# A change to a kernel

A Trainium2 kernel in raw Bass. Each change is traced through the code before it is run; then its result is given, and at the end why.

## The inputs

From the reference program:

~~~python
D_MODEL = 1024
BATCH = 1
SEQ = 1024
DEPTH = 2
N_A_LAYERS = DEPTH // 2
N_B_LAYERS = DEPTH - N_A_LAYERS
HG_HEADS = 8
HG_DK = 128
HG_DV = D_MODEL // HG_HEADS
HG_KEY_WIDTH = HG_HEADS * HG_DK
HG_VAL_WIDTH = HG_HEADS * HG_DV
HG_CHUNK = 64
SWA_Q_HEADS = 16
SWA_KV_HEADS = 4
SWA_GROUP = SWA_Q_HEADS // SWA_KV_HEADS
SWA_HEAD_DIM = 64
SWA_WIDTH = SWA_Q_HEADS * SWA_HEAD_DIM
SWA_KV_WIDTH = SWA_KV_HEADS * SWA_HEAD_DIM
WINDOW = 128
SWA_BLOCK = WINDOW
MEM_TOKENS = 256
MEM_HEADS = 4
MEM_HEAD_DIM = 128
MEM_WIDTH = MEM_HEADS * MEM_HEAD_DIM
ROPE_THETA = 10000.0
NORM_EPS = 1e-6
A_IN_SPLITS = (HG_KEY_WIDTH, HG_KEY_WIDTH, HG_VAL_WIDTH, HG_VAL_WIDTH, MEM_WIDTH, MEM_WIDTH)
B_IN_SPLITS = (SWA_WIDTH, SWA_WIDTH, MEM_WIDTH, MEM_WIDTH)
A_IN_WIDTH = sum(A_IN_SPLITS)
B_IN_WIDTH = sum(B_IN_SPLITS)
A_OUT_WIDTH = HG_VAL_WIDTH + MEM_WIDTH
B_OUT_WIDTH = SWA_WIDTH + MEM_WIDTH
kernel_name = "yoco_hgrn2_swa_sink_memory_trunk"
_drawn_inputs = setup_inputs
def setup_inputs(seed: int = 0) -> dict:
    key = jax.random.key(seed)
    ks = jax.random.split(key, 20)
    def nrm(k, shape, scale):
        return jax.random.normal(k, shape, jnp.float32) * scale
    x = nrm(ks[0], (BATCH, SEQ, D_MODEL), 1.0)
    mem = nrm(ks[1], (BATCH, MEM_TOKENS, D_MODEL), 1.0)
    offsets = jax.random.randint(ks[2], (BATCH, 1), 0, 4096, dtype=jnp.int32)
    positions = offsets + jnp.arange(SEQ, dtype=jnp.int32)[None, :]
    return {
        "x": x,
        "mem": mem,
        "positions": positions,
        "pre_norm_g": 1.0 + nrm(ks[3], (DEPTH, D_MODEL), 0.02),
        "post_norm_g": 1.0 + nrm(ks[4], (DEPTH, D_MODEL), 0.02),
        "mem_norm_g": 1.0 + nrm(ks[5], (DEPTH, D_MODEL), 0.02),
        "w_mem_kv": nrm(ks[6], (DEPTH, D_MODEL, 2 * MEM_WIDTH), D_MODEL ** -0.5),
        "a_w_in": nrm(ks[7], (N_A_LAYERS, D_MODEL, A_IN_WIDTH), D_MODEL ** -0.5),
        "a_lb_logits": nrm(ks[8], (N_A_LAYERS + 1, HG_KEY_WIDTH), 0.5),
        "a_out_norm_g": 1.0 + nrm(ks[9], (N_A_LAYERS, HG_VAL_WIDTH), 0.02),
        "a_w_out": nrm(ks[10], (N_A_LAYERS, A_OUT_WIDTH, D_MODEL), A_OUT_WIDTH ** -0.5),
        "kv_norm_g": 1.0 + nrm(ks[11], (D_MODEL,), 0.02),
        "w_kv_shared": nrm(ks[12], (D_MODEL, 2 * SWA_KV_WIDTH), D_MODEL ** -0.5),
        "b_w_in": nrm(ks[13], (N_B_LAYERS, D_MODEL, B_IN_WIDTH), D_MODEL ** -0.5),
        "b_sinks": nrm(ks[14], (N_B_LAYERS, SWA_Q_HEADS), 0.5),
        "b_w_out": nrm(ks[15], (N_B_LAYERS, B_OUT_WIDTH, D_MODEL), B_OUT_WIDTH ** -0.5),
    }
def setup_inputs(seed=0):
    import zlib
    import numpy as np
    out = dict(_drawn_inputs(seed))
    spreads = {}
    factors = {'mem_norm_g': 7.435, 'a_out_norm_g': 10.677, 'kv_norm_g': 17.197, 'b_sinks': 48.527}
    for name, (base, spread) in spreads.items():
        noise = np.random.default_rng([zlib.crc32(name.encode()), seed]).standard_normal(out[name].shape)
        drawn = base * np.exp(spread * noise) if base else spread * noise
        out[name] = __import__('jax').numpy.asarray(drawn.astype(out[name].dtype))
    for name, factor in factors.items():
        out[name] = (out[name] * factor).astype(out[name].dtype)
    return out
~~~

## The kernel

This version passes the check below. Parts that the changes do not touch are left out, as marked.

~~~python
from contextlib import ExitStack
import numpy as np
import concourse.bass as bass
from concourse import mybir
F32 = mybir.dt.float32
F32R = mybir.dt.float32r
I32 = mybir.dt.int32
U8 = mybir.dt.uint8
ACT = mybir.ActivationFunctionType
ALU = mybir.AluOpType
AX = mybir.AxisListType
P = 128
D = 1024
T = 1024
KB = D // P
HALF = 512
HEADS = 8
CH = T // P
LEVELS = 7
MT = 256
MH = 4
EB = 12
GROUPS = 4
DH = 64
EPS = 1e-6
BIG = float(2.0 ** 62)
MEM_SCALE = float(P) ** -0.5
SWA_SCALE = float(DH) ** -0.5
NEG = -1e38
PI = float(np.pi)
N_H = 0
N_AM = N_H + 4 * HEADS
N_AO = N_AM + 4 * MH
N_K = N_AO + KB
N_S = N_K + 4
# ... lines 36 to 42 stand in the diff
        self.n = base + 4 * stage + i
        self.before = base // 2 + 2 * stage + i // 2
def wait(eng, semaphore, value):
    if not (isinstance(value, int) and value <= 0):
        eng.wait_ge(semaphore, value)
def build(nc, x, mem, positions, pre_g, post_g, mem_g, w_mem, a_w_in, lb_logits, out_g, a_w_out, kv_g,
          w_kv, b_w_in, sinks, b_w_out, c_ident, c_level, c_window, c_freq, h_dram, k_dram, out):
    ctx = ExitStack()
    with ctx:
        def sem(name):
            return ctx.enter_context(nc.semaphore(name))
        def psum(name, shape, dt=F32):
            return ctx.enter_context(nc.psum_tensor(name, shape, dt))
        place = [-(-nc.sbuf_base // 64) * 64]
        def sb(name, shape, dt=F32, at=None):
            size = int(np.prod(shape[1:])) * (1 if dt == U8 else 4)
            if at is None:
                at = place[0]
                place[0] += -(-size // 64) * 64
            return nc.alloc_sbuf_tensor_at(name, shape, dt, offset=at)
        X = sb("X", [P, 16, T], F32R)
        O = sb("O", [P, EB, T])
        w_raw = sb("w_raw", [P, 2, EB, P])
        w_hi = sb("w_hi", [P, 2, EB, P], F32R)
        w_lo = sb("w_lo", [P, 2, EB, P], F32R)
        ident = sb("ident", [P, P])
        ones = sb("ones", [P, P])
        r2_at = place[0]
        level_mask = sb("level_mask", [P, LEVELS, HALF], U8)
        ST = sb("ST", [P, 2, P])
        R2 = sb("R2", [P, T], at=r2_at)
        assert r2_at + 4 * T <= place[0]
# ... lines 75 to 87 left out
        EL = sb("EL", [P, CH])
# ... lines 89 to 95 left out
        ROW = 4 * T
        def ar(name, row, shape, dt=F32):
            return sb(name, shape, dt, at=arena + int(row * ROW))
        CUM = ar("CUM", 0, [P, T])
        KK = ar("KK", 1, [P, T])
        Q = ar("Q", 2, [P, 2, T])
        E2 = ar("E2", 4, [P, 2, T])
        KH = ar("KH", 6, [P, 2, T])
        QH = ar("QH", 8, [P, 2, HALF])
        PT = ar("PT", 9, [P, T])
        TV = ar("TV", 10, [P, T])
        SQ = ar("SQ", 11, [P, HALF])
        RN = ar("RN", 11.5, [P, HALF])
        XS = E2
        RB0 = PT
        MHI = ar("MHI", 0, [P, KB, MT], F32R)
        MLO = ar("MLO", 2, [P, KB, MT], F32R)
        MP = ar("MP", 4, [P, 2, 2, MT])
        PTM = ar("PTM", 5, [P, 2, T])
        MS = [ar("MS0", 5, [P, KB, MT]), ar("MS1", 4, [P, KB, MT])]
        MSQ = [ar("MSQ0", 8, [P, 2, MT]), ar("MSQ1", 9.5, [P, 2, MT])]
        MQ = ar("MQ", 7, [P, T])
        MT1 = ar("MT1", 8, [P, T])
        KM = ar("KM", 9, [P, MT])
        TVM = ar("TVM", 9.25, [P, MT])
        VM = ar("VM", 9.5, [P, 2, P])
        RBM = [q[:, 0, :] for q in MSQ]
        ROPE_AT = 10
        rope_c = ar("rope_c", ROPE_AT, [P, T])
        rope_s = ar("rope_s", ROPE_AT + 1, [P, T])
        assert arena + (ROPE_AT + 2) * ROW <= nc.sbuf_usable_end, (arena, nc.sbuf_usable_end)
        OLO = ar("OLO", 0, [P, 8, T], F32R)
        HR = ar("HR", 0, [P, KB, T])
        RB = ar("RB", 8, [P, T])
        KST = ar("KST", 0, [P, 2, T])
        KP = ar("KP", 2, [P, 2, T])
        VALL = ar("VALL", 4, [P, CH, 2 * P])
        VG = ar("VG", 6, [P, CH, DH])
        QR = ar("QR", 6.5, [P, 2, T])
        PTS = ar("PTS", 8.5, [P, 2, 4, P])
        LMF = O[:, 8:12, :].rearrange("p a t -> p (a t)")[:, 0:LEVELS * HALF].rearrange("p (l t) -> p l t", l=LEVELS)
        T1 = O[:, 8, :]
        T2 = O[:, 9, :]
        VN = O[:, 10, :]
        KDT = O[:, 11, :]
        RA = O[:, 9, :]
# ... lines 142 to 148 stand in the diff
        MB = psum("MB", [P, HALF])
        SCF = SC[:, :, :].rearrange("p a t -> p (a t)")
        s_const = sem("s_const")
        s_x_in = [sem(f"s_x_in{e}") for e in range(KB)]
        s_memset = sem("s_memset")
        s_w_in = [sem("s_w_in0"), sem("s_w_in1")]
        s_w_scaled = sem("s_w_scaled")
        s_whi = sem("s_whi")
        s_wlo = sem("s_wlo")
        s_whi_x = sem("s_whi_x")
        s_wlo_x = sem("s_wlo_x")
        s_mm = sem("s_mm")
        s_lb = sem("s_lb")
        s_level = sem("s_level")
        s_lbd = sem("s_lbd")
        s_xsq = sem("s_xsq")
        s_xss = sem("s_xss")
        s_rb0 = sem("s_rb0")
        s_xs = sem("s_xs")
        s_xhi = sem("s_xhi")
        s_xlo = sem("s_xlo")
        s_h_out = [sem("s_h_out0"), sem("s_h_out1")]
        s_sg = sem("s_sg")
        s_clamp = sem("s_clamp")
        s_silu = sem("s_silu")
        s_k = sem("s_k")
        s_cum = sem("s_cum")
        s_tv = sem("s_tv")
        s_vT = sem("s_vT")
        s_vn = sem("s_vn")
# ... lines 179 to 269 left out
        s_spT = sem("s_spT")
# ... lines 271 to 284 left out
        def _(sp):
            for e in range(KB):
                sp.dma_start(O[:, e, :], x[:, e, :]).then_inc(s_x_in[e], 16)
            for dst, src in (
                (ident[:, :], c_ident), (window[:, :], c_window), (freq[:, :], c_freq),
# ... lines 290 to 333 left out
            def residual(layer, src, dst, stored):
# ... lines 335 to 337 left out
                for j in range(KB):
                    wait_row(sp, layer, j)
                    sp.dma_start(dst[:, j, :], O[:, j, :]).then_inc(stored[j % 2], 16)
# ... lines 341 to 343 left out
            with sp.Fori(0, GROUPS) as g:
                for i in range(4):
                    at = g * 2 + i % 2
                    load(Tile(N_S, g, i), part(b_w_in, at + KB if i < 2 else at))
# ... lines 348 to 355 left out
        def _(pe):
# ... lines 357 to 394 left out
            def hgrn_units(r):
                def v_turn(part):
                    def unit():
# ... lines 398 to 401 left out
                        for c in range(4):
                            at = (4 * part + c) * P
                            mm = nc.tensor.transpose(MB[:, c * P:(c + 1) * P], TV[:, at:at + P], ident[:, :])
# ... lines 405 to 418 left out
                def level(l):
                    def unit():
# ... lines 421 to 425 left out
                        for c in range(CH):
# ... lines 427 to 430 left out
                def kd_turn(part):
                    def unit():
# ... lines 433 to 437 left out
                        for c in range(4):
                            at = (4 * part + c) * P
                            mm = nc.tensor.transpose(MB[:, c * P:(c + 1) * P], E2[:, 0, at:at + P], ident[:, :])
                        mm.then_inc(s_kdT, 1)
                    return unit
                def chunk(c):
                    def unit():
# ... lines 445 to 454 left out
                        if c > 0:
                            pe.wait_ge(s_st, (CH - 1) * r + c)
# ... lines 457 to 460 left out
                        if c < CH - 1:
# ... lines 462 to 515 left out
            def mem_units(layer, m, last=False):
                r = MH * layer + m
                def v_turn():
                    pe.wait_ge(s_tvm, r + 1)
                    for a in range(2):
                        mm = nc.tensor.transpose(MB[:, a * P:(a + 1) * P], TVM[:, a * P:(a + 1) * P], ident[:, :])
                    mm.then_inc(s_vmT, 1)
                def scores(j):
                    def unit():
                        if j == 0:
                            pe.wait_ge(s_km, r + 1)
                            pe.wait_ge(s_mq, r + 1)
                        if j >= 2:
                            pe.wait_ge(s_mexp, 4 * r + j - 1)
                        for a in range(2):
                            at = (2 * j + a) * P
                            mm = nc.tensor.matmul(SC[:, j % 2, a * MT:(a + 1) * MT], MQ[:, at:at + P], KM[:, :],
                                                  start=True, stop=True)
                        mm.then_inc(s_msc, 1)
                    return unit
                def turn(j):
                    def unit():
# ... lines 538 to 542 left out
                        for b in range(2):
                            for a in range(2):
                                mm = nc.tensor.transpose(MB[:, (2 * b + a) * P:(2 * b + a + 1) * P],
                                                         MP[:, j % 2, a, b * P:(b + 1) * P], ident[:, :])
# ... lines 547 to 558 left out
                s, t, v = scores, turn, values
# ... lines 560 to 582 left out
            def out_phase(base, layer):
# ... lines 584 to 602 left out
                for half in range(2):
                    nc.tensor.matmul(SC[:, half, :], ones[:, :], O[:, 10, half * HALF:(half + 1) * HALF],
                                     start=True, stop=False)
                pe.wait_ge(s_ysq, KB * (layer + 1))
                for half in range(2):
                    mm = nc.tensor.matmul(SC[:, half, :], ones[:, :], O[:, 9, half * HALF:(half + 1) * HALF],
# ... lines 609 to 612 left out
            def row_ready(j):
# ... lines 614 to 616 left out
                for half in range(2):
                    mm = nc.tensor.matmul(SC[:, half, :], ones[:, :], O[:, 8 + j % 2, half * HALF:(half + 1) * HALF],
# ... lines 619 to 627 left out
            tile(Tile(N_K, 0, 3))
            for i in range(2):
                pe.wait_ge(s_tvs, i + 1)
                for part in range(2):
                    if i or part:
                        pe.wait_ge(s_vs, 2 * i + part)
                    for c in range(4):
                        at = (4 * part + c) * P
                        mm = nc.tensor.transpose(MB[:, c * P:(c + 1) * P], T1[:, at:at + P] if i == 0 else RA[:, at:at + P],
                                                 ident[:, :])
                    mm.then_inc(s_vsT, 1)
            def swa_units(r, begin=SWA_ROUNDS):
                def scores(b):
                    def unit():
                        if b == 0:
                            pe.wait_ge(s_kp, 16 * 4 * (r + 1))
                            pe.wait_ge(s_rot, 2 + 2 * r + 2)
                        for p in range(2):
                            if b:
                                pe.wait_ge(s_msk, 16 * r + 2 * b + p - 1)
                            lo = P if b == 0 else 0
                            sc = SC[:, p, :].rearrange("q (h k) -> q h k", h=2)
                            mm = nc.tensor.matmul(sc[:, :, lo:2 * P], QR[:, p, b * P:(b + 1) * P],
                                                  KP[:, :, (b - 1) * P + lo:(b + 1) * P], start=True, stop=True)
                            mm.then_inc(s_sc, 1)
                    return unit
                def turn(b, k):
                    def unit():
                        pe.wait_ge(s_spn, CH * r + b + 1)
                        if b:
# ... lines 658 to 664 stand in the diff
                    def unit():
                        pe.wait_ge(s_spt, 15 * r + 2 * b + 1)
                        if b == 0:
                            pe.wait_ge(s_vg, r + 1)
                        else:
                            pe.wait_ge(s_so, CH * r + b)
                        blocks = (1,) if b == 0 else (0, 1)
                        for odd in range(2):
                            for k in blocks:
                                heads = PTS[:, k, odd:4:2, :]
                                mm = nc.tensor.matmul(OB[odd * DH:(odd + 1) * DH, 0:2 * P],
                                                      VG[:, b - 1 + k, :], heads, start=(k == blocks[0]), stop=(k == 1))
                        mm.then_inc(s_spv, 1)
                    return unit
                steps = [{}, {}, {}, {}]
                def put(k, unit):
# ... lines 681 to 692 stand in the diff
            def swa_stage(g, units):
                tiles = [Tile(N_S, g, i) for i in range(4)]
                pe.wait_ge(s_rot, 2 + 2 * g - 1) if not (isinstance(g, int) and g == 0) else pe.wait_ge(s_tvs, 1)
                tile(tiles[0], units[0])
                pe.wait_ge(s_rot, 2 + 2 * g) if not (isinstance(g, int) and g == 0) else pe.wait_ge(s_tvs, 2)
                tile(tiles[1], units[1])
                pe.wait_ge(s_sgate, 2 * g + 1)
                tile(tiles[2], units[2])
                pe.wait_ge(s_sgate, 2 * g + 2)
                tile(tiles[3], units[3])
            swa_stage(0, (None,) * 4)
            with pe.Fori(1, GROUPS) as g:
                swa_stage(g, swa_units(g - 1))
            u = swa_units(GROUPS - 1, SWA_LAST_ROUNDS)
            pe.wait_ge(s_rot, 2 + 2 * GROUPS - 1)
            tile(Tile(N_BM, 0, 0), u[0])
            pe.wait_ge(s_rot, 2 + 2 * GROUPS)
            tile(Tile(N_BM, 0, 1), u[1])
            for e in range(KB):
                mem_sum(1, e)()
            alone(u[2:])
            mem_phase(N_BM, 1)
            out_phase(N_BO, 1)
        @block.scalar
        def _(act):
            A = nc.scalar.activation
            def w_high(t, scaled=None, rows=slice(0, KB), extra=False):
                act.wait_ge(s_w_in[t.slot], 16 * (t.before + 1))
                if scaled is not None:
                    act.wait_ge(s_w_scaled, scaled)
                wait(act, s_mm, t.n - 1)
                A(w_hi[:, t.slot, rows, :], w_raw[:, t.slot, rows, :], ACT.Copy).then_inc(s_whi_x if extra else s_whi, 1)
# ... lines 725 to 731 left out
            for e in range(KB):
# ... lines 733 to 735 left out
                A(KH[:, e % 2, :], O[:, e, :], ACT.Square).then_inc(s_xsq, 1)
            act.wait_ge(s_lbd, 1)
            A(lbt[:, :, :], lb2[:, :, :], ACT.Exp).then_inc(s_lb, 1)
            w_high(Tile(N_H, 0, 0))
# ... lines 740 to 747 left out
            def hgrn_steps(r):
# ... lines 749 to 760 left out
                def q_decay():
                    act.wait_ge(s_hat, LEVELS * r + 6)
                    A(E2[:, 1, :], CUM[:, :], ACT.Exp).then_inc(s_dec, 1)
                    A(EL[:, :], CUM[:, P - 1:T:P], ACT.Exp).then_inc(s_el, 1)
# ... lines 765 to 813 left out
            def head_stage(h, project, attend):
# ... lines 815 to 820 left out
                w_high(tiles[1])
# ... lines 822 to 828 left out
                w_high(tiles[2])
# ... lines 830 to 851 left out
                w_high(tiles[3])
# ... lines 853 to 864 left out
                if project:
                    w_high(Tile(N_H, h + 1, 0))
# ... lines 867 to 885 left out
            def mem_attend(layer, m):
# ... lines 887 to 890 left out
                def exps(j):
                    act.wait_ge(s_mneg, 4 * r + j + 1)
                    for a in range(2):
                        e = A(MP[:, j % 2, a, :], SC[:, j % 2, a * MT:(a + 1) * MT], ACT.Exp, scale=MEM_SCALE,
                              bias=sm_neg[:, j % 2, a:a + 1], accum_out=sm_den[:, j % 2, a:a + 1])
                    e.then_inc(s_mexp, 1)
# ... lines 897 to 899 left out
                return v_copy, exps, p_copy
            def mem_stage(base, layer, m, project, attend, gain, last=False):
                r = MH * layer + m
                if attend:
                    v_copy, exps, p_copy = mem_attend(layer, m - 1)
                    act.wait_ge(s_mm, Tile(base, m, 0).n)
                    A(TVM[:, :], Z[:, 1, 0:MT], ACT.Copy).then_inc(s_tvm, 1)
                if project and attend:
                    w_high(Tile(base, m, 1), 20 + 2 * m + 2 if gain else None)
                if attend:
                    v_copy()
                    exps(0)
                    exps(1)
                    p_copy(0)
                    exps(2)
                    p_copy(1)
                    exps(3)
                    p_copy(2)
                    p_copy(3)
                if project and attend:
                    w_high(Tile(base, m, 2))
# ... lines 921 to 925 left out
                if project:
                    if attend:
                        w_high(Tile(base, m, 3))
# ... lines 929 to 931 left out
                    if gain and not last:
                        w_high(Tile(base, m + 1, 0), 20 + 2 * m + 3)
                    else:
                        w_high(Tile(base, m + 1, 0))
# ... lines 936 to 945 left out
            def out_phase(base, layer):
                v_copy, exps, p_copy = mem_attend(layer, MH - 1)
                def split(*rows):
                    for e in rows:
                        A(X[:, e, :], O[:, e, :], ACT.Copy).then_inc(s_ohi, 1)
# ... lines 951 to 954 left out
                else:
                    act.wait_ge(s_so, CH * GROUPS)
                w_high(Tile(base, 0, 0), rows=slice(KB, EB), extra=True)
                v_copy()
                split(0, 1, 2)
                exps(0)
                exps(1)
# ... lines 962 to 964 left out
                exps(2)
                p_copy(1)
                split(5)
                exps(3)
# ... lines 969 to 973 left out
                def one(s, i, last=False):
                    t = Tile(base, s, i)
                    j = 4 * s + i
                    if not last:
                        w_high(Tile(base, s, i + 1) if i < 3 else Tile(base, s + 1, 0), rows=slice(0, EB))
                    elif layer == 0:
                        w_high(Tile(N_K, 0, 0), 1)
# ... lines 981 to 983 left out
                    A(O[:, 8 + i % 2, :], Z[:, i % 2, :], ACT.Square).then_inc(s_ysq, 1)
                    A(O[:, j, :], Z[:, i % 2, :], ACT.Copy, scale=post_col[:, layer, j:j + 1]).then_inc(s_y, 1)
# ... lines 986 to 989 left out
                    one(1, i, last=(i == 3))
                    if layer == 0 and i == 0:
                        act.wait_ge(s_rtg, 1)
                        A(rope_s[:, :], rope_s[:, :], ACT.Sin)
                        A(rope_c[:, :], rope_c[:, :], ACT.Sin).then_inc(s_rope, 1)
                        nc.scalar.preload_act_table_set("natural_log_exp_and_others")
                act.wait_ge(s_yss, layer + 1)
                A(RB[:, :], SCF, ACT.Ln, scale=1.0 / D, bias=eps_c[:, :])\
                    .then_inc(s_rbl, 1)
                act.wait_ge(s_rbl, layer + 1)
                A(RB[:, :], RB[:, :], ACT.Exp, scale=-0.5).then_inc(s_rb, 1)
            mem_phase(N_AM, 0)
            out_phase(N_AO, 0)
            w_high(Tile(N_K, 0, 1), 2)
            for j in range(KB):
                wait_row(act, 0, j)
                A(X[:, j, :], O[:, j, :], ACT.Copy).then_inc(s_xhi, 1)
                if j >= 2:
                    act.wait_ge(s_hss, j - 1)
                A(O[:, 8 + j % 2, :], O[:, j, :], ACT.Square).then_inc(s_hsq, 1)
            act.wait_ge(s_hss, KB)
            A(R2[:, :], SCF, ACT.Ln, scale=1.0 / D, bias=eps_c[:, :]).then_inc(s_rb2l, 1)
            act.wait_ge(s_rb2l, 1)
            A(R2[:, :], R2[:, :], ACT.Exp, scale=-0.5).then_inc(s_rb2, 1)
            w_high(Tile(N_K, 0, 2), 3)
            w_high(Tile(N_K, 0, 3), 4)
            w_high(Tile(N_S, 0, 0), 5)
            for i in range(2):
                for part in range(2):
                    act.wait_ge(s_vsT, 2 * i + part + 1)
                    A(VALL[:, 4 * part:4 * part + 4, i * P:(i + 1) * P], MB[:, :], ACT.Copy).then_inc(s_vs, 1)
# ... lines 1021 to 1027 stand in the diff
                          accum_out=sm_den[:, b % 2, h:h + 1])
                    A(sm_snk[:, b % 2, :], sm_snk[:, b % 2, :], ACT.Exp).then_inc(s_sexp, 1)
                def p_copy(b, k):
                    act.wait_ge(s_spT, 15 * r + (2 * b + k if b else 1))
                    if b:
                        act.wait_ge(s_spv, CH * r + b)
                    A(PTS[:, k, :, :], MB[:, :], ACT.Copy).then_inc(s_spt, 1)
                return exps, p_copy
            def swa_stage(g, project, attend):
                tiles = [Tile(N_S, g, i) for i in range(4)]
                if attend:
                    exps, p_copy = swa_attend(g - 1)
                def rounds(i0, i1):
                    for i in range(i0, i1):
                        copies(i)
                        if i < CH:
                            exps(i)
                def copies(i, halves=(0, 1)):
                    for k in halves:
                        if i > 2 or (i == 2 and k == 1):
                            p_copy(i - 2, k)
                def gate(i, step):
                    if step == 0:
                        act.wait_ge(s_zs, 2 * g + i + 1)
                        wait(act, s_sgate, 2 * g + i)
                        A(T1, Z[:, i, :], ACT.Exp, scale=-1.0).then_inc(s_ssg, 1)
                    else:
                        act.wait_ge(s_sclamp, 2 * g + i + 1)
                        A(T1, T1, ACT.Ln, bias=1.0).then_inc(s_ssg, 1)
                        act.wait_ge(s_ssg, 6 * g + 3 * i + 2)
                        A(T1, T1, ACT.Exp, scale=-1.0).then_inc(s_ssg, 1)
# ... lines 1059 to 1091 stand in the diff
                if attend:
                    exps(5)
                    rounds(6, 7)
                    if not project:
                        w_high(tiles[3])
                        mem_squares(1)
                        mem_inverse(1)
                    copies(7)
                if project:
                    w_high(Tile(N_S, g + 1, 0), scaled + 5)
                if attend:
                    exps(7)
                    rounds(CH, CH + 2)
                if project:
                    if isinstance(g, int) and g == 0:
                        act.wait_ge(s_vs, 4)
                    else:
                        act.wait_ge(s_spv, CH * g)
                    A(VG[:, :, :], VALL[:, :, bass.ds(g * DH, DH)], ACT.Copy).then_inc(s_vg, 1)
            swa_stage(0, True, False)
            with act.Fori(1, GROUPS) as g:
                swa_stage(g, True, True)
            swa_stage(GROUPS, False, True)
            mem_phase(N_BM, 1)
            out_phase(N_BO, 1)
        @block.vector
        def _(dve):
            TT = nc.vector.tensor_tensor
            STT = nc.vector.scalar_tensor_tensor
            TS = nc.vector.tensor_scalar
            def w_low(t, rows=slice(0, KB), extra=False):
                dve.wait_ge(s_whi_x if extra else s_whi, (1 + (t.n > N_AO)) if extra else t.n + 1)
                TT(w_lo[:, t.slot, rows, :], w_raw[:, t.slot, rows, :], w_hi[:, t.slot, rows, :].bitcast(F32),
                   ALU.subtract).then_inc(s_wlo_x if extra else s_wlo, 1)
            nc.vector.memset(ones[:, :], 1.0).then_inc(s_memset, 1)
            nc.vector.memset(eps_c[:, :], EPS).then_inc(s_memset, 1)
            dve.wait_ge(s_const, 16 * (N_CONST - 1))
            nc.vector.tensor_copy(level_mask[:, :, :], LMF).then_inc(s_level, 1)
            TT(lb[:, :], lb2[:, 0, :], lb2[:, 1, :], ALU.max).then_inc(s_memset, 1)
            dve.wait_ge(s_memset, 3)
            TT(lb2[:, :, :], lb2[:, :, :], bc(lb[:, :], 2), ALU.subtract).then_inc(s_lbd, 1)
            dve.wait_ge(s_lb, 1)
            TT(lb[:, :], lbt[:, 0, :], lbt[:, 1, :], ALU.add).then_inc(s_lbd, 1)
            dve.wait_ge(s_lbd, 2)
            nc.vector.reciprocal(lb[:, :], lb[:, :]).then_inc(s_lbd, 1)
# ... lines 1137 to 1141 left out
            for e in range(KB + 1):
                if 2 <= e < KB:
                    dve.wait_ge(s_xlo, e - 1)
                if e < KB:
                    STT(XS[:, e % 2, :], O[:, e, :], pre_col[:, 0, e:e + 1], RB0[:, :], ALU.mult, ALU.mult)\
# ... lines 1147 to 1154 left out
            def hgrn_steps(r):
                def dif(l):
# ... lines 1157 to 1163 left out
                    TT(e, c, c[:, :, half - 1:half].to_broadcast([P, T // (2 * half), 2 * half]), ALU.subtract)\
                        .then_inc(s_dif, 1)
                def dif_end():
                    dve.wait_ge(s_hat, LEVELS * r + LEVELS)
                    c = CUM[:, :].rearrange("p (n b) -> p n b", b=P)
                    TT(E2[:, 0, :].rearrange("p (n b) -> p n b", b=P), c[:, :, P - 1:P].to_broadcast([P, CH, P]), c,
                       ALU.subtract).then_inc(s_dif, 1)
                def diagonal(part):
                    dve.wait_ge(s_diag, 2 * r + part + 1)
                    TT(PT[:, part * HALF:(part + 1) * HALF].rearrange("p (c t) -> p c t", c=4),
                       SC[:, part, :].rearrange("p (c t) -> p c t", c=4), bc(ident[:, :], 4), ALU.mult)\
# ... lines 1175 to 1187 left out
                def state(c):
                    dve.wait_ge(s_stm, (CH - 1) * r + c + 1)
# ... lines 1190 to 1192 left out
                    else:
                        dve.wait_ge(s_el, r + 1)
                        dve.wait_ge(s_st, (CH - 1) * r + c)
                        i = STT(ST[:, (c + 1) % 2, :], ST[:, c % 2, :], EL[:, c:c + 1], st, ALU.mult, ALU.add)
                    i.then_inc(s_st, 1)
                def gate(part):
                    o = O[:, bass.ds(r, 1), part * HALF:(part + 1) * HALF]
# ... lines 1200 to 1202 left out
            def mem_gate(layer):
                r = MH * layer
                dve.wait_ge(s_msg, 3 * r + 3)
                TT(O[:, 8, :], Z[:, 0, :], T1, ALU.mult).then_inc(s_mgate, 1)
            def head_stage(h, project, attend):
# ... lines 1208 to 1238 left out
                if project:
                    clamp(T1, s_sg, 10 * h + 4, s_clamp)
                    dve.wait_ge(s_sg, 10 * h + 6)
                    TT(O[:, bass.ds(h, 1), :], Z[:, 1:2, :], T1.unsqueeze(1), ALU.mult).then_inc(s_silu, 1)
# ... lines 1243 to 1261 left out
                if project:
                    dve.wait_ge(s_sg, 10 * h + 10)
                    for c in range(CH):
# ... lines 1265 to 1286 left out
            def mem_attend(layer, m):
# ... lines 1288 to 1301 left out
                def gate(half):
                    dve.wait_ge(s_mpv, 2 * r + half + 1)
                    o = O[:, bass.ds(m + 8, 1), half * HALF:(half + 1) * HALF]
                    TT(o, OB[:, :].unsqueeze(1), o, ALU.mult).then_inc(s_mo, 1)
                return maximum, normalise, gate
            def mem_stage(base, layer, m, project, attend):
# ... lines 1308 to 1321 left out
                if project and attend:
# ... lines 1323 to 1328 left out
                    TT(O[:, bass.ds(m + 8, 1), :], Z[:, 0:1, :], MT1[:, :].unsqueeze(1), ALU.mult).then_inc(s_mgate, 1)
# ... lines 1330 to 1377 left out
            def out_phase(base, layer):
                maximum, normalise, gate = mem_attend(layer, MH - 1)
                def split(*rows):
                    for e in rows:
                        dve.wait_ge(s_ohi, EB * layer + e + 1)
                        lo = X[:, 12 + e, :] if e < 4 else OLO[:, e - 4, :]
                        TT(lo, O[:, e, :], X[:, e, :].bitcast(F32), ALU.subtract).then_inc(s_olo, 1)
# ... lines 1385 to 1411 left out
                for i, j in enumerate(DVE_ROWS[layer]):
                    dve.wait_ge(s_hr[j], 16 * (layer + 1))
                    TT(O[:, j, :], O[:, j, :], RB[:, :], ALU.mult).then_inc(s_yn, 1)
                    dve.wait_ge(s_yn, layer * len(DVE_ROWS[0]) + i + 1)
                    TT(O[:, j, :], O[:, j, :], HR[:, j, :], ALU.add).then_inc(s_h, 1)
                    if layer == 0:
                        until = max(0, j - 1) if i + 1 < len(DVE_ROWS[0]) else KB
                        for e in range(low, until):
                            dve.wait_ge(s_xhi, KB + e + 1)
                            TT(X[:, 8 + e, :], O[:, e, :], X[:, e, :].bitcast(F32), ALU.subtract).then_inc(s_xlo, 1)
                        low = until
            mem_phase(N_AM, 0)
            out_phase(N_AO, 0)
            w_low(Tile(N_K, 0, 1))
            dve.wait_ge(s_rope, 1)
            dve.wait_ge(s_rb2, 1)
            TT(rope_c[:, :], rope_c[:, :], R2[:, :], ALU.mult).then_inc(s_rt, 1)
            TT(rope_s[:, :], rope_s[:, :], R2[:, :], ALU.mult).then_inc(s_rt, 1)
            dve.wait_ge(s_rt, 18)
            def rotate(slot, before, to, ra):
                z = Z[:, slot, :]
                wait(dve, s_rot, before)
                TT(ra, z, rope_c[:, :], ALU.mult).then_inc(s_ra, 1)
                TT(z, z, rope_s[:, :], ALU.mult).then_inc(s_ra, 1)
                dve.wait_ge(s_ra, 2 * (before + 1))
                TT(to[0:64, :], ra[0:64, :], Z[64:128, slot, :], ALU.subtract)
                TT(to[64:128, :], ra[64:128, :], Z[0:64, slot, :], ALU.add).then_inc(s_rot, 1)
            for i in range(2):
                w_low(Tile(N_K, 0, i + 2))
                dve.wait_ge(s_mm, N_K + i + 1)
                rotate(i, i, KST[:, i, :], RA)
            for i, to in enumerate((T1, RA)):
                dve.wait_ge(s_mm, N_K + 3 + i)
                if i:
                    dve.wait_ge(s_rot, 2)
                TT(to, Z[:, i, :], R2[:, :], ALU.mult).then_inc(s_tvs, 1)
                if i == 0:
                    w_low(Tile(N_S, 0, 0))
            for stored in s_h_out:
                dve.wait_ge(stored, 16 * KB // 2)
# ... lines 1452 to 1460 stand in the diff
                           bc(window[:, lo:], 2), ALU.add).then_inc(s_msk, 1)
                    dve.wait_ge(s_msk, 16 * r + 2 * b + 2)
                    nc.vector.tensor_reduce(sm_max[:, b % 2, :], sm[:, :, lo:], AX.X, ALU.max).then_inc(s_smax, 1)
                    dve.wait_ge(s_smax, CH * r + b + 1)
                    sink = sink_b[:, bass.ds(4 * r, 4)]
                    STT(sm_max[:, b % 2, :], sm_max[:, b % 2, :], SWA_SCALE, sink, ALU.mult, ALU.max).then_inc(s_sm, 1)
                    dve.wait_ge(s_sm, 2 * (CH * r + b) + 1)
                    TT(sm_snk[:, b % 2, :], sink, sm_max[:, b % 2, :], ALU.subtract).then_inc(s_sm, 1)
# ... lines 1469 to 1475 stand in the diff
                    nc.vector.reciprocal(sm_inv[:, b % 2, :], sm_den[:, b % 2, :]).then_inc(s_sinv, 1)
                    dve.wait_ge(s_sinv, CH * r + b + 1)
                    for h in range(4):
                        i = TS(sm[:, h, lo:], sm[:, h, lo:], sm_inv[:, b % 2, h:h + 1], None, ALU.mult)
                    i.then_inc(s_spn, 1)
                def gate(b):
                    dve.wait_ge(s_spv, CH * r + b + 1)
                    o = O[:, bass.ds(2 * r, 2), b * P:(b + 1) * P]
                    TT(o, OB[:, 0:2 * P].rearrange("p (a t) -> p a t", a=2), o,
                       ALU.mult).then_inc(s_so, 1)
                return mask, normalise, gate
# ... lines 1487 to 1498 stand in the diff
                    dve.wait_ge(s_mm, Tile(N_S, g, i).n + 1)
                    TT(Z[:, i, :], Z[:, i, :], R2[:, :], ALU.mult).then_inc(s_zs if project else s_mz, 1)
                def silu(i):
                    dve.wait_ge(s_ssg, 6 * g + 3 * i + 3)
                    TT(O[:, bass.ds(2 * g + i, 1), :], Z[:, i:i + 1, :], T1.unsqueeze(1), ALU.mult).then_inc(s_sgate, 1)
                if attend:
# ... lines 1505 to 1550 stand in the diff
            swa_stage(GROUPS, False, True)
            mem_phase(N_BM, 1)
            out_phase(N_BO, 1)
        @block.gpsimd
        def _(pool):
            GT = nc.gpsimd.tensor_tensor
            pool.wait_ge(s_xss, KB)
            nc.gpsimd.memset(KH[:, :, :], 0.0).then_inc(s_kz, 1)
            pool.wait_ge(s_kz, 1)
            def hgrn(r):
                q1 = Q[:, bass.ds(r % 2, 1), :].rearrange("p a t -> p (a t)")
                pool.wait_ge(s_silu, 2 * r + 1)
                for l in range(LEVELS):
                    half = 1 << l
                    def halves(ap):
                        return ap.rearrange("p (n f i) -> p n f i", f=2, i=half)
                    e = halves(E2[:, l % 2, :])
                    pool.wait_ge(s_dec, 9 * r + l + 1)
                    if l >= 2:
                        pool.wait_ge(s_lev, LEVELS * r + l - 1)
                    GT(halves(KH[:, l % 2, :])[:, :, 0, :], halves(KK[:, :])[:, :, 0, :], e[:, :, 0, :], ALU.mult)
                    GT(QH[:, l % 2, :].rearrange("p (n i) -> p n i", i=half), halves(q1)[:, :, 1, :], e[:, :, 1, :],
                       ALU.mult).then_inc(s_hat, 1)
                pool.wait_ge(s_dec, 9 * r + 8)
                pool.wait_ge(s_diag, 2 * r + 2)
                pool.wait_ge(s_hat, LEVELS * (r + 1))
                GT(q1, q1, E2[:, 1, :], ALU.mult).then_inc(s_qc, 1)
                pool.wait_ge(s_dec, 9 * r + 9)
                GT(E2[:, 0, :], KK[:, :], E2[:, 0, :], ALU.mult).then_inc(s_kd, 1)
                for part in range(2):
                    o = O[:, bass.ds(r, 1), part * HALF:(part + 1) * HALF]
# ... lines 1582 to 1587 left out
            def out_phase(layer):
                acc = O[:, 10, :]
                for j in range(KB - 1):
                    pool.wait_ge(s_ysq, KB * layer + j + 1)
                    if j == 0:
                        nc.gpsimd.tensor_copy(acc, O[:, 8, :]).then_inc(s_acc, 1)
                    else:
                        pool.wait_ge(s_acc, (KB - 1) * layer + j)
                        GT(acc, acc, O[:, 8 + j % 2, :], ALU.add).then_inc(s_acc, 1)
# ... lines 1597 to 1600 left out
                for i, j in enumerate(POOL_ROWS[layer]):
                    pool.wait_ge(s_hr[j], 16 * (layer + 1))
                    GT(O[:, j, :], O[:, j, :], RB[:, :], ALU.mult).then_inc(s_yp, 1)
                    pool.wait_ge(s_yp, layer * len(POOL_ROWS[0]) + i + 1)
                    GT(O[:, j, :], O[:, j, :], HR[:, j, :], ALU.add).then_inc(s_hp, 1)
# ... lines 1606 to 1610 left out
            pool.dma_start(RTI[:, :], positions.to_broadcast([P, T])).then_inc(s_pos, 16)
# ... lines 1612 to 1614 left out
            scale(Tile(N_S, 0, 0), pre_col[:, 1, :])
# ... lines 1616 to 1624 left out
            def swa(g, first=False):
                for i in range(1, 4):
                    scale(Tile(N_S, g, i), pre_col[:, 1, :])
                scale(Tile(N_S, g + 1, 0), pre_col[:, 1, :])
# ... lines 1629 to 1646 left out
def constants():
    ident = np.eye(P, dtype=np.float32)
    s = np.arange(P)[:, None]
    level = np.zeros((P, LEVELS, CH, P // 2), np.float32)
# ... lines 1651 to 1659 left out
    return {"c_ident": ident, "c_level": level.reshape(P, LEVELS, HALF), "c_window": window, "c_freq": freq}
# ... lines 1661 to 1667 left out
def _features(a):
    return a.T.reshape(-1, P, a.shape[0]).transpose(1, 0, 2)
# ... lines 1670 to 1682 left out
def kernel(**inputs):
# ... lines 1684 to 1691 left out
    args.append(nc.dram_tensor("h_scratch", (P, KB, T), F32, kind="Internal").ap())
    args.append(nc.dram_tensor("k_scratch", (GROUPS, 2, DH // 2, T), F32, kind="Internal").ap())
    args.append(nc.dram_tensor("out_0", (P, KB, T), F32, kind="ExternalOutput").ap())
    build(nc, *args)
    r = run(nc, [arrays], core_ids=[0])
    return np.ascontiguousarray(r.results[0]["out_0"].transpose(2, 1, 0).reshape(1, T, D))
~~~

## The check

Each version is built for the chip and then run in the instruction-level simulator with its race detector on. The run must end, and the outputs must be finite and agree with the reference within bounds. A version can fail by a data race, a semaphore race, a deadlock, NaN or inf, wrong values, a read of memory that it has not written, or a refusal by the build. The simulator fills memory that was never written with NaN and refuses most reads of bytes that still belong to an earlier tile.

## Change 1, to the kernel above

~~~diff
--- before.py
+++ after.py
@@ -36,7 +36,7 @@
 N_BM = N_S + 4 * GROUPS
 N_BO = N_BM + 4 * MH
 SWA_ROUNDS = (3, 6, 9, 12, 15, 18, 21, 23, 26, 29)
-SWA_LAST_ROUNDS = (3, 5, 6, 8, 9, 11, 12, 16, 18, 20)
+SWA_LAST_ROUNDS = (3, 4, 6, 7, 9, 10, 12, 13, 16, 18)
 class Tile:
     def __init__(self, base, stage, i):
         self.slot = i % 2
@@ -142,7 +142,7 @@
         MX = O[:, 9, :].rearrange("p (a t) -> p a t", a=2)
         RTI = ar("RTI", 9, [P, T], I32)
         RTK = ar("RTK", 9, [P, T])
-        SM = O[:, 10:12, :]
+        SM = [O[:, 10, :], O[:, 11, :], ar("SM2", 0, [P, T])]
         Z = psum("Z", [P, 2, T])
         SC = psum("SC", [P, 2, HALF])
         OB = psum("OB", [P, HALF])
@@ -658,7 +658,7 @@
                             pe.wait_ge(s_spt, 15 * r + 2 * b - 1 + k)
                         for h in range(4):
                             mm = nc.tensor.transpose(MB[:, h * P:(h + 1) * P],
-                                                     SM[:, b % 2, (2 * h + k) * P:(2 * h + k + 1) * P], ident[:, :])
+                                                     SM[b % 3][:, (2 * h + k) * P:(2 * h + k + 1) * P], ident[:, :])
                         mm.then_inc(s_spT, 1)
                     return unit
                 def values(b):
@@ -681,12 +681,12 @@
                     steps[k // KB].setdefault(k % KB, []).append(unit)
                 for i, k in enumerate(begin):
                     b = i - 2
+                    if i < CH:
+                        put(k, scores(i))
                     if b > 0:
                         put(k, turn(b, 0))
                     if b >= 0:
                         put(k + 1, turn(b, 1))
-                    if i < CH:
-                        put(k + 1, scores(i))
                     if b >= 0:
                         put(min(k + 2, 4 * KB - 1), values(b))
                 return steps
@@ -1021,7 +1021,7 @@
             def swa_attend(r):
                 def exps(b):
                     lo = P if b == 0 else 0
-                    sm = SM[:, b % 2, :].rearrange("p (h k) -> p h k", h=4)
+                    sm = SM[b % 3].rearrange("p (h k) -> p h k", h=4)
                     act.wait_ge(s_sneg, CH * r + b + 1)
                     for h in range(4):
                         A(sm[:, h, lo:], sm[:, h, lo:], ACT.Exp, scale=SWA_SCALE, bias=sm_neg[:, b % 2, h:h + 1],
@@ -1059,33 +1059,25 @@
                 scaled = 4 + 4 * g
                 w_high(tiles[1], scaled + 2)
                 if attend:
-                    rounds(0, 1)
+                    rounds(0, 2)
                 w_high(tiles[2], scaled + 3 if project else None)
                 if project:
                     gate(0, 0)
                 else:
                     gate_step(1, 0)
                 if attend:
-                    exps(1)
-                    copies(2)
+                    rounds(2, 3)
                 if project:
                     gate(0, 1)
                 else:
                     gate_step(1, 1)
                     gate_step(1, 2)
                 if attend:
-                    copies(3, (0,))
-                    exps(2)
-                    copies(3, (1,))
-                    exps(3)
+                    rounds(3, 5)
                 if project:
                     w_high(tiles[3], scaled + 4)
-                if attend:
-                    copies(4)
-                if project:
                     gate(1, 0)
                 if attend:
-                    exps(4)
                     copies(5)
                 if project:
                     gate(1, 1)
@@ -1452,9 +1444,9 @@
             def swa_attend(r):
                 def mask(b):
                     lo = P if b == 0 else 0
-                    sm = SM[:, b % 2, :].rearrange("p (h k) -> p h k", h=4)
-                    if b >= 2:
-                        dve.wait_ge(s_spT, 15 * r + 2 * (b - 2) + 1)
+                    sm = SM[b % 3].rearrange("p (h k) -> p h k", h=4)
+                    if b >= 3:
+                        dve.wait_ge(s_spT, 15 * r + 2 * (b - 3) + 1)
                     for p in range(2):
                         dve.wait_ge(s_sc, 16 * r + 2 * b + p + 1)
                         TT(sm[:, 2 * p:2 * p + 2, lo:], SC[:, p, :].rearrange("p (h k) -> p h k", h=2)[:, :, lo:],
@@ -1469,7 +1461,7 @@
                     TS(sm_neg[:, b % 2, :], sm_max[:, b % 2, :], -1.0, None, ALU.mult).then_inc(s_sneg, 1)
                 def normalise(b):
                     lo = P if b == 0 else 0
-                    sm = SM[:, b % 2, :].rearrange("p (h k) -> p h k", h=4)
+                    sm = SM[b % 3].rearrange("p (h k) -> p h k", h=4)
                     dve.wait_ge(s_sexp, CH * r + b + 1)
                     TT(sm_den[:, b % 2, :], sm_den[:, b % 2, :], sm_snk[:, b % 2, :], ALU.add).then_inc(s_sden, 1)
                     dve.wait_ge(s_sden, CH * r + b + 1)
@@ -1487,12 +1479,11 @@
             def swa_stage(g, project, attend):
                 if attend:
                     mask, normalise, gate = swa_attend(g - 1)
-                def begin(i):
+                def round_(i):
+                    if attend and i < CH:
+                        mask(i)
                     if attend and 1 <= i <= CH:
                         normalise(i - 1)
-                def end(i):
-                    if attend and i < CH:
-                        mask(i)
                     if attend and i >= 2:
                         gate(i - 2)
                 def scale(i):
@@ -1505,46 +1496,38 @@
                     dve.wait_ge(s_mm, Tile(N_S, g, 0).n)
                     rotate(1, 2 + 2 * (g - 1) + 1, QR[:, 1, :], RA)
                 w_low(Tile(N_S, g, 1))
-                end(0)
-                begin(1)
+                round_(0)
+                round_(1)
                 w_low(Tile(N_S, g, 2))
                 scale(0)
-                end(1)
+                round_(2)
                 if project:
                     clamp(T1, s_ssg, 6 * g + 1, s_sclamp)
                 else:
                     clamp(T1, s_msg, 3 * MH + 1, s_mclamp)
-                begin(2)
-                end(2)
+                round_(3)
                 if project:
                     silu(0)
                 else:
                     mem_gate(1)
-                begin(3)
-                end(3)
-                begin(4)
+                round_(4)
                 if project:
                     w_low(Tile(N_S, g, 3))
                     scale(1)
-                end(4)
-                if project:
                     clamp(T1, s_ssg, 6 * g + 4, s_sclamp)
-                begin(5)
-                end(5)
+                round_(5)
                 if project:
                     silu(1)
-                for i in range(6, CH):
-                    begin(i)
-                    end(i)
+                round_(6)
+                round_(7)
                 w_low(Tile(N_S, g + 1, 0) if project else Tile(N_S, g, 3))
-                begin(CH)
-                end(CH)
+                round_(CH)
                 if project:
                     dve.wait_ge(s_mm, Tile(N_S, g, 2).n + 1)
                     rotate(0, 2 + 2 * g, QR[:, 0, :], RA)
                 else:
                     mem_prepare(1)
-                end(CH + 1)
+                round_(CH + 1)
             swa_stage(0, True, False)
             with dve.Fori(1, GROUPS) as g:
                 swa_stage(g, True, True)
~~~

### Trace

1. The hunks in order:
- `SWA_LAST_ROUNDS` moves the start slots of the last group's rounds.
- `SM` becomes three buffers: `O[:, 10]`, `O[:, 11]` and new `SM2` at arena row 0, one row of 4096 bytes.
- The PE `turn` reads `SM[b % 3]`.
- The put order changes: `scores(i)` goes at `k`, before `turn`, instead of at `k + 1`.
- ACT `exps` uses `SM[b % 3]`. ACT `swa_stage` regroups its rounds.
- DVE `mask` and `normalise` use `SM[b % 3]`, and the reuse wait moves to `b - 3`.
- DVE `round_` does mask, normalise(i-1), gate(i-2). Its order against clamps, silu, scales and `w_low` is regrouped.

2. Reuse of SM. Turns per group count 1 for b=0 and 2 for each later b, so block b is finished at 15r + 2b + 1. `mask(3)` waits 15r+1 (block 0, slot 0), and `mask(7)` waits 15r+9 (block 4, slot 1). Both are exact. At a group change, `mask(0)` overwrites slot 0, last held by block 6. It waits for `s_sc` of the new group, whose matmul follows all old turns on the PE. The Trainium skill's TensorE page has MATMULs complete in program order, so that closes.

3. Who else owns row 0? `KST[:, 0, :]` covers exactly those bytes. The first write to SM2 is `mask(2)`, behind `s_sc`, behind `pe.wait_ge(s_kp, ...)`. The KP load must follow the K store through DRAM, but the Pool lines that order these are left out. `MHI` also covers row 0, later. SM2's last block is 5, and DVE passes `gate(6)` (values 6, later than turn 5 on the PE) before `mem_prepare(1)`. The printed part shows no conflict. VALL (4-6), KP (2-4), VG, QR and PTS lie elsewhere. SM2 lies inside the arena that the assert already bounds, so no space is added.

4. The small tiles remain `b % 2`. `mask(i)` now precedes `normalise(i-1)`. Does `mask(2)` overwrite `sm_snk[0]` before its reader? `normalise(0)` ran in round 1 and waited on `s_sden`, so the read is done. `sm_neg[0]` was read by `exps(0)`, and `normalise(0)` waited `s_sexp`. `exps(2)` writes `sm_den[0]` after `s_sneg` of block 2, which follows `normalise(0)`. This closes.

5. SC banks: `scores(b)` half p waits `s_msk` at 16r+2b+p-1. For b=1, p=0 that is 16r+1, meaning mask(0) half 0 has read bank 0. This is correct for an earlier `scores` too.

6. The ordinary group, `SWA_ROUNDS` = (3,6,9,...). Tile 0 has scores 0 at 3 and scores 1 at 6. Tile 1 has scores 2 at 9, turn(0,1) at 10, values 0 at 11, scores 3 and turn(1,0) at 12, turn(1,1) at 13, values 1 at 14, and scores 4 and turn(2,0) at 15. ACT does exps 0 and 1, `w_high(tiles[2])`, `gate(0,0)`, p_copy(0,1), exps 2, `gate(0,1)`, then rounds 3 and 4. `p_copy(2,1)` in `rounds(3, 5)` needs turn(2,1) at slot 16, in tile 2. That tile needs `s_sgate` 2g+1 from `silu(0)`, which sits after `round_(3)`. `round_(3)` needs exps 2 and values 1, both earlier, so there is no cycle. `silu(1)`, after `round_(5)`, needs values 3 at slot 20 in tile 2 and p_copy(3,1) from `copies(5)`. This also closes. The late slots hold: slot 23 runs values 4, scores 7, turn(5,0), and values 7 falls at 31.

7. The last group, new list (3,4,6,7,9,10,12,13,16,18), r=3. Slots by hand:
- 3: scores 0. 4: scores 1. 6: scores 2.
- 7: turn(0,1), scores 3, turn(1,0).
- 8: values 0, turn(1,1). 9: values 1, scores 4, turn(2,0).
- 10: turn(2,1), scores 5, turn(3,0). 11: values 2, turn(3,1).
- 12: values 3, scores 6, turn(4,0). 13: turn(4,1), scores 7, turn(5,0).
- 14: values 4, turn(5,1). 15: values 5. 16: turn(6,0).

The PE takes `u[0]` (0-7), `u[1]` (8-15), then `for e in range(KB): mem_sum(1, e)()`, then `alone(u[2:])`. So turn(5,1) and values 5 now stand before `mem_sum`. With the old list i=7 began at 16, so all of block 5's turns and values stood after it.

8. Can turn(5,1) proceed? It waits `pe.wait_ge(s_spt, 15 * r + 2 * b - 1 + k)` = 45 + 10 = 55. The copies of group 3 count (0,1)=1, (1,0)=2, up to (4,1)=9, then (5,0)=10. So 55 is met only by `p_copy(5, 0)`.

9. Where does ACT issue it? `copies(7)` calls `p_copy(5, k)`. With `project` false, the printed order is `exps(5)`, `rounds(6, 7)` (p_copy of block 4, exps 6), `w_high(tiles[3])`, `mem_squares(1)`, `mem_inverse(1)`, then `copies(7)`. These lines were not moved with the new slot list.

10. Does ACT stop before `copies(7)`? The bodies of `mem_squares`, `mem_inverse` and `mem_sum` are left out. What prints is `MSQ1`, shape [P, 2, MT]: two slots for the squares of KB = 8 rows. A third square must wait for the PE to consume the first, and the inverse needs the finished sum from the PE. Both come from `mem_sum(1, e)`, which the PE reaches only after turn(5,1). The cycle is PE turn(5,1) -> ACT `p_copy(5, 0)` -> ACT `mem_squares`/`mem_inverse` -> PE `mem_sum` -> PE turn(5,1). DVE cannot break it, as it supplies neither increment.

11. A possible earlier stop: turn(1,0) at slot 7 is in tile 0 and waits `s_spt` 45+1, from p_copy(0,1) in `rounds(2, 3)`. That follows `gate_step(1, 0)`, which presumably needs DVE `scale(0)` (`s_mz`), which waits for tile 0's `s_mm`. If the unit of slot 7 runs before the tile's last matmul, the cycle already closes here. The body of `tile` is left out, so this one stays possible.

12. Weighing: buffers, counts and the loop groups hold as printed. The riskiest memory access, SM2 over KST, is behind `s_kp`. The last group does not hold: turn(5,1) was moved ahead of `mem_sum` on the PE while ACT keeps `copies(7)` behind `mem_inverse(1)`. It does not depend on timing. The forecast is a deadlock in the last sliding-window stage.

Verdict before the run: it deadlocks (chance of passing: 5 in 100).

### Result

The version deadlocked.

~~~text
DeadlockException: Deadlock detected!
simulate(): machine quiescent with 48 timeline(s) still parked — deadlock:
  core 0 I-3545: parked on SemWait { wait: SyncWait { sync_type: semaphore, id: 237, ant_name: Some("s_spt"), wait_mode: sem_ge_imm, wait_value: Some(55), wait_reg: None }, receive_overhead_ns: 29 }
  core 0 I-5543: parked on SemWait { wait: SyncWait { sync_type: semaphore, id: 117, ant_name: Some("s_mm"), wait_mode: sem_ge_imm, wait_value: Some(78), wait_reg: None }, receive_overhead_ns: 8 }
[cut]
~~~

## Trying a fix

Steps 8 to 10 found it: `s_spt` 55 is turn(5,1), slot 14. The other wait, `s_mm` 78, likely ACT's, matches `w_high(tiles[3])` (79 - 1), already ahead of `mem_squares`; the message is cut. Block 5 must start past slot 15: starts 16, 18, 20 match ACT's unmoved `copies(7)`.

~~~diff
--- before.py
+++ after.py
@@ -37,5 +37,5 @@
 N_BO = N_BM + 4 * MH
 SWA_ROUNDS = (3, 6, 9, 12, 15, 18, 21, 23, 26, 29)
-SWA_LAST_ROUNDS = (3, 4, 6, 7, 9, 10, 12, 13, 16, 18)
+SWA_LAST_ROUNDS = (3, 4, 6, 7, 9, 10, 12, 16, 18, 20)
 class Tile:
     def __init__(self, base, stage, i):
~~~

Tile 1 then ends with values 4 at slot 14, so 78 arrives, ACT squares the memory rows, and turn(5,1) follows `mem_sum` in slot 17. Scores 7, at slot 16, still precedes what `mask(7)` needs. The three buffers, the new put order and the earlier starts of rounds 1, 3 and 5 stay. The remaining risk is a second fault in the memory phase, where `MHI` takes over `SM2`; `gate(6)` should order that. Chance of passing: 88 in 100.

The patched version passed the check.

The run confirms that starts 16, 18 and 20 cure the deadlock; no chip ran the patched version. The last three rounds give back their earlier starts, and block 5's overlap with tile 77. "must start past slot 15" is too strong: turn(5,0) had passed at slot 13, and turn(5,1) is the first unit that needs `copies(7)`. "Scores 7 ... precedes what `mask(7)` needs" is wrong: `mask(7)` waits for scores 7 itself. Whichever engine is parked on 78, `s_mm` is below 78, so ACT cannot be past the wait in `w_high(tiles[3])`.

## Why change 1 failed

The rule comes from the code: on an in-order queue, a wait must not stand before the increment that its own awaited event needs. In the original list block 5's turns began at slot 16, after tile 77 and `mem_sum`, and that protected ACT's order. A chip would hang too: the Trainium skill's page on debugging hangs names unsatisfiable semaphore waits as a cause.

The trace in hindsight. Right outcome, and nearly the right cause. Steps 7 to 9 decided it.

Step 10 is false where it says "The cycle is PE turn(5,1) -> ACT `p_copy(5, 0)` -> ACT `mem_squares`/`mem_inverse` -> PE `mem_sum`": ACT is not past `w_high(tiles[3])`, the call before `mem_squares(1)`, because its wait for `s_mm` 78 needs tile 77's completion, which the PE issues only after turn(5,1). The squares argument rested on left-out bodies.

Step 11's doubt is settled: the PE passed turn(1,0), which waits for 46, and stood at 55. `w_high(tiles[2])`, ahead of `p_copy(0, 1)` on ACT, waits for tile 76's completion, so that completion must precede turn(1,0) on the PE. The patched version keeps that arrangement. SM2 over KST in step 3 rests on left-out Pool lines, and `MHI` over `SM2`, there and in the fix, on the left-out writes of `MHI`; the patched version passed with both.

To carry over. When interleaved units are moved to earlier slots of a matmul tile, recount which copy each moved unit waits for and check that the other engine does not hold that copy behind a wait for an increment that the PE issues only after the moved unit; the tile's completion, which `w_high` waits for, can be one.
